# A change to a kernel

A Trainium2 kernel in Tile for eight cores. Each change is traced through the code before it is run; then its result is given, and at the end why.

## The inputs

From the reference program:

~~~python
D_MODEL = 1024
BATCH = 1
SEQ = 256
DEPTH = 2
GLA_HEADS = 4
GLA_DK = 128
GLA_DV = 128
GLA_LOWRANK = 16
GLA_GATE_NORM = 16.0
GLA_CHUNK = 64
MOBA_HEADS = 8
MOBA_HD = 64
MOBA_BLOCK = 256
MOBA_TOPK = 3
MOBA_QCHUNK = 64
ROPE_THETA = 10000.0
MLSTM_HEADS = 4
MLSTM_DQK = 64
MLSTM_DV = 128
MLSTM_CHUNK = 64
MLSTM_CONV = 4
D_FF = 4 * D_MODEL
N_BRANCH = 3
EPS = 1e-6
GLA_K = GLA_HEADS * GLA_DK
GLA_V = GLA_HEADS * GLA_DV
MOBA_W = MOBA_HEADS * MOBA_HD
MLSTM_QK = MLSTM_HEADS * MLSTM_DQK
MLSTM_V = MLSTM_HEADS * MLSTM_DV
IN_SPLITS = (GLA_K, GLA_K, GLA_V, GLA_V, GLA_LOWRANK,
             MOBA_W, MOBA_W, MOBA_W,
             MLSTM_QK, MLSTM_QK, MLSTM_V, MLSTM_V, MLSTM_HEADS, MLSTM_HEADS,
             N_BRANCH * D_MODEL)
D_IN = sum(IN_SPLITS)
kernel_name = "hybrid_gla_moba_mlstm_block"
_drawn_inputs = setup_float32
def setup_float32(seed: int = 0) -> dict:
    key = jax.random.key(0)
    ks = jax.random.split(key, 24)
    def nrm(k, shape, fan_in):
        return jax.random.normal(k, shape, jnp.float32) * (fan_in ** -0.5)
    def gain(k, shape):
        return 1.0 + 0.02 * jax.random.normal(k, shape, jnp.float32)
    f_bias = (jnp.linspace(3.0, 6.0, MLSTM_HEADS, dtype=jnp.float32)[None, :]
              + 0.1 * jax.random.normal(ks[10], (DEPTH, MLSTM_HEADS), jnp.float32))
    return {
        "x": jax.random.normal(ks[0], (BATCH, SEQ, D_MODEL), jnp.float32),
        "norm1_g": gain(ks[1], (DEPTH, D_MODEL)),
        "w_in": nrm(ks[2], (DEPTH, D_MODEL, D_IN), D_MODEL),
        "gla_a_up": nrm(ks[3], (DEPTH, GLA_LOWRANK, GLA_K), GLA_LOWRANK),
        "gla_a_b": 0.02 * jax.random.normal(ks[4], (DEPTH, GLA_K), jnp.float32),
        "gla_norm_g": gain(ks[5], (DEPTH, GLA_DV)),
        "moba_qn_g": gain(ks[6], (DEPTH, MOBA_HD)),
        "moba_kn_g": gain(ks[7], (DEPTH, MOBA_HD)),
        "mlstm_conv_w": nrm(ks[8], (DEPTH, MLSTM_CONV, 2 * MLSTM_QK), MLSTM_CONV),
        "mlstm_i_b": 0.1 * jax.random.normal(ks[9], (DEPTH, MLSTM_HEADS), jnp.float32),
        "mlstm_f_b": f_bias,
        "mlstm_norm_g": gain(ks[11], (DEPTH, MLSTM_DV)),
        "gate_b": 0.02 * jax.random.normal(ks[12], (DEPTH, N_BRANCH * D_MODEL), jnp.float32),
        "w_br_gla": nrm(ks[13], (DEPTH, GLA_V, D_MODEL), GLA_V),
        "w_br_moba": nrm(ks[14], (DEPTH, MOBA_W, D_MODEL), MOBA_W),
        "w_br_mlstm": nrm(ks[15], (DEPTH, MLSTM_V, D_MODEL), MLSTM_V),
        "w_out": nrm(ks[16], (DEPTH, D_MODEL, D_MODEL), D_MODEL),
        "norm2_g": gain(ks[17], (DEPTH, D_MODEL)),
        "w_ff1": nrm(ks[18], (DEPTH, D_MODEL, D_FF), D_MODEL),
        "w_ff2": nrm(ks[19], (DEPTH, D_FF, D_MODEL), D_FF),
    }
def setup_float32(seed=0):
    import zlib
    import numpy as np
    out = dict(_drawn_inputs(seed))
    spreads = {}
    factors = {'gla_a_b': 8.0,
     'gla_norm_g': 6.367,
     'moba_qn_g': 8.0,
     'moba_kn_g': 8.0,
     'mlstm_i_b': 8.0,
     'mlstm_norm_g': 7.184,
     'gate_b': 8.0}
    for name, (base, spread) in spreads.items():
        noise = np.random.default_rng([zlib.crc32(name.encode()), seed]).standard_normal(out[name].shape)
        drawn = base * np.exp(spread * noise) if base else spread * noise
        out[name] = __import__('jax').numpy.asarray(drawn.astype(out[name].dtype))
    for name, factor in factors.items():
        out[name] = (out[name] * factor).astype(out[name].dtype)
    return out
def setup_inputs():
    return {k: jnp.asarray(v).astype(jnp.bfloat16) for k, v in setup_float32(0).items()}
~~~

## The kernel

This version passes the check below. Parts that the changes do not touch are left out, as marked.

~~~python
import math
import numpy as np
import ml_dtypes
from concourse import bass, mybir
BF = mybir.dt.bfloat16
F32 = mybir.dt.float32
F32R = mybir.dt.float32r
AF = mybir.ActivationFunctionType
OP = mybir.AluOpType
AX = mybir.AxisListType
GR = [list(range(8))]
C8 = ("core_a", "core_b", "hbm")
EPS = 1e-6
NW = 321
SYNC = mybir.DependencyInfo(mybir.DependencyClass.Sync, mybir.DependencyReason.DATA)
def input_shard_spec():
    return {
        "w_br_gla": (None, None, C8),
        "w_br_moba": (None, None, C8),
        "w_br_mlstm": (None, None, C8),
        "w_out": (None, None, C8),
        "w_ff1": (None, None, C8),
# ... lines 23 to 25 left out
    cst = np.zeros((8, 128, 20), np.float32)
# ... lines 27 to 34 left out
        rows = np.zeros(128)
# ... lines 36 to 76 left out
def kernel(tc, ins, outs):
# ... lines 78 to 89 left out
    ET = mybir.EngineType
# ... lines 91 to 96 left out
    ):
        def ps(name, dt=F32):
            return pp.tile([128, 512 if dt == F32 else 1024], dt, tag="bank", name=name)
        def wt(shape, dt, name):
            return wp.tile(shape, dt, name=name)
        def at(shape, dt, name):
            return ap.tile(shape, dt, name=name)
        W = [dict() for _ in range(2)]
        w_in = ins["w_in"]
        def win(l, c0, n):
            return w_in[l][:, bass.ds(c0, n)].rearrange("(k p) n -> p k n", p=128)
# ... lines 108 to 145 left out
        def load_gate(l, eng):
            w = W[l]
            return [eng.dma_start(out=w["gate"][:, :, br, :], in_=win(l, own + 5144 + br * 1024, 128)) for br in (0, 2, 1)]
# ... lines 149 to 156 left out
        def load_f1(l, eng, zs):
            src = ins["w_ff1"][l].rearrange("(k p) n -> p k n", p=128)
            return [eng.dma_start(out=W[l]["f1"][:, 2 * z:2 * z + 2], in_=src[:, 2 * z:2 * z + 2]) for z in zs]
        def load_f2(l, eng, zs):
            src = ins["w_ff2"][l].rearrange("(k p) n -> p k n", p=128)
            return [eng.dma_start(out=W[l]["f2"][:, :, c * 256:c * 256 + 256], in_=src[:, :, c * 256:c * 256 + 256]) for c in zs]
        def after(dmas, event):
            for dma in dmas:
                tc.add_manual_dep(dma.ins, event.ins.name, SYNC, reason="paced prefetch")
        sy = nc.sync
        xtok = wt([128, 2, 1024], BF, "xtok")
        idb = wt([128, 128], BF, "idb")
# ... lines 169 to 185 left out
        cst = wt([128, 152], F32, "cst")
# ... lines 187 to 224 left out
        up = pk[:, 4, :]
# ... lines 226 to 229 left out
        v.memset(zer[:], 0.0)
        onesf = wt([128, 1], F32, "onesf")
        v.memset(onesf[:], 1.0)
        rqk = wt([128, 2, 4, 64], F32R, "rqk")
        v.memset(rqk[:].bitcast(F32), 0.0)
        mhalf = wt([128, 4], F32, "mhalf")
        v.memset(mhalf[:], -0.5)
        qs = wt([128, 260], BF, "qs")
        ks = wt([128, 260], BF, "ks")
        v.memset(qs[:], 0.0)
        v.memset(ks[:], 0.0)
        va = wt([128, 2, 130], BF, "va")
# ... lines 242 to 246 left out
        def table(func):
            s.activation(dum2[:], dum[:], func)
        wbank = pwm.tile([128, 256], F32, name="wbank")
        def warm(n):
            for _ in range(n):
                pe.matmul(wbank[:], lhsT=onesb[:], rhs=zer[:], start=True, stop=True)
# ... lines 253 to 285 left out
        xT = at([128, 2, 8, 128], BF, "xT")
# ... lines 287 to 295 left out
        rh = at([128, 2], F32, "rh")
        rg = at([128, 2], F32, "rg")
# ... lines 298 to 324 left out
        rows = {}
# ... lines 326 to 352 left out
        cv = [dict(), dict()]
# ... lines 354 to 363 left out
        def setup_conv(l, eng):
            d, col = cv[l], rows["conv"]
            cw = wt([128, 8], F32, f"cw{l}")
            eng.tensor_scalar(out=cw[:, 0:4], in0=col[:, l * 4:l * 4 + 4], scalar1=cst[:, 5:6], scalar2=None, op0=OP.mult)
            eng.tensor_scalar(out=cw[:, 4:8], in0=col[:, 8 + l * 4:12 + l * 4], scalar1=cst[:, 7:8], scalar2=None, op0=OP.mult)
            eng.tensor_tensor(out=cw[:, 3:4], in0=cw[:, 3:4], in1=cst[:, 6:7], op=OP.add)
            eng.tensor_tensor(out=cw[:, 7:8], in0=cw[:, 7:8], in1=cst[:, 8:9], op=OP.add)
            dg = wt([128, 8, 128], BF, f"dg{l}")
            d["dg"] = dg
            def build(ts, e):
                for t in ts:
                    if e is s:
                        s.activation(dg[:, t, :], idb[:], AF.Copy, scale=cw[:, t:t + 1])
                        continue
                    e.tensor_scalar(out=dg[:, t, :], in0=idb[:], scalar1=cw[:, t:t + 1], scalar2=None, op0=OP.mult)
            d["build"] = build
        def setup_rope(l):
            d = cv[l]
            TC = wt([128, 2, 2, 64], F32, f"TC{l}")
            TS = wt([128, 2, 2, 64], F32, f"TS{l}")
            gq = rows["b"][:, l, :].rearrange("p (w e) -> p w e", w=2)
            e = g
            e.tensor_tensor(
                out=TC[:].rearrange("p b w (h f) -> p b (w h) f", h=2),
                in0=rope[:, :, 0:1, :].to_broadcast([128, 2, 4, 32]),
                in1=rows["b"][:, l:l + 1, :].rearrange("p o (w f) -> p o w f", f=32).to_broadcast([128, 2, 4, 32]),
                op=OP.mult)
            for b in range(2):
                for h in range(2):
                    hs = slice(h * 32, h * 32 + 32)
                    e.tensor_tensor(out=TS[:, b, :, hs], in0=rope[:, b, 1 + h:2 + h, :].to_broadcast([128, 2, 32]), in1=gq[:, :, 32 - h * 32:64 - h * 32], op=OP.mult)
            d["TC"], d["TS"] = TC, TS
        def setup_rest(l, e):
            d, col = cv[l], rows["r"]
            hb = wt([128, 3], F32, f"hb{l}")
            e.tensor_scalar(out=hb[:], in0=col[:, 2 + 3 * l:5 + 3 * l], scalar1=0.5, scalar2=None, op0=OP.mult)
            d["hb"] = hb
            g2h = wt([128, 1], F32, f"g2h{l}")
            e.tensor_scalar(out=g2h[:], in0=col[:, l:1 + l], scalar1=0.5, scalar2=None, op0=OP.mult)
            d["g2h"] = g2h
            d["g2"] = col[:, l:1 + l]
            gn = wt([128, 2], F32, f"gn{l}")
            e.tensor_scalar(out=gn[:, 0:1], in0=col[:, 8 + l:9 + l], scalar1=cst[:, 3:4], scalar2=0.5, op0=OP.mult, op1=OP.mult)
            e.tensor_scalar(out=gn[:, 1:2], in0=col[:, 10 + l:11 + l], scalar1=cst[:, 4:5], scalar2=0.5, op0=OP.mult, op1=OP.mult)
            e.tensor_tensor(out=gn[:, 0:1], in0=gn[:, 0:1], in1=gn[:, 1:2], op=OP.add)
            d["gn"] = gn[:, 0:1]
# ... lines 410 to 412 left out
        def open_cc(outs_, sems, stream):
            cm = tc.collective(replica_groups=GR, shared_outs=outs_, sems=sems, stream=stream)
            return cm, cm.__enter__()
        def send(cc, z, dst, src, pattern="R p f -> S p R f", a2a=False, **kw):
            kw["rearrange" if a2a else "repeat"] = pattern
            return cc.remote_dma_broadcast_einops(dst, src, remote_sem=cc.sems[z], **kw)
        for l in range(2):
# ... lines 420 to 429 left out
            def proj(p, o, wk, k0=0, k1=8):
                for k in range(k0, k1):
                    pe.matmul(p[:, o:o + 256], lhsT=wk(k), rhs=xT[:, :, k, :], start=(k == 0), stop=(k == 7))
# ... lines 433 to 445 left out
            if l == 0:
                rows_a()
                rows_conv()
                rows_b()
                warm(4)
                setup_gate(0)
                setup_rope(0)
            for b in range(2):
                p = ps(f"pQ{l}{b}")
# ... lines 455 to 463 left out
                    pe.matmul(pG[:, b * 129:b * 129 + 129], lhsT=xT[:, b, k, :], rhs=w["tok"][:, k, 192:321], start=(k == 0), stop=(k == 7))
                if l == 1 and b == 0:
                    incs = pend1()
            TC, TS = d["TC"], d["TS"]
            def rot_a(b, e):
                e.tensor_tensor(out=ro2[:, b, :, 0:32], in0=qkv[:, b, 0:2, 32:64], in1=TS[:, b, :, 0:32], op=OP.mult)
                e.tensor_tensor(out=ro2[:, b, :, 32:64], in0=qkv[:, b, 0:2, 0:32], in1=TS[:, b, :, 32:64], op=OP.mult)
                e.tensor_tensor(out=ro1[:, b], in0=qkv[:, b, 0:2, :], in1=TC[:, b], op=OP.mult)
            def rot_b(b, e):
                e.tensor_tensor(out=rqk[:, b, 0, :], in0=ro1[:, b, 0, :], in1=ro2[:, b, 0, :], op=OP.add)
                e.tensor_tensor(out=rk[:, b, :], in0=ro1[:, b, 1, :], in1=ro2[:, b, 1, :], op=OP.add)
            def norms():
                v.tensor_scalar(out=erm[:], in0=rm[:], scalar1=EPS, scalar2=None, op0=OP.mult)
                v.tensor_tensor(out=ss[:], in0=ss[:], in1=erm[:].rearrange("p (b o) -> p b o", o=1).to_broadcast([128, 2, 2]), op=OP.add)
                g.tensor_tensor(out=rn[:].rearrange("p b w -> p (b w)"), in0=ss[:].rearrange("p b w -> p (b w)"), in1=mhalf[:], op=OP.pow)
            if l == 1:
                rot_a(0, v)
                rot_b(0, v)
                st = pend2(incs)
                rpow = rowscale()
                after(load_gate(1, sy) + load_mid(1, sy) + load_f1(1, sy, range(2)), rpow)
                rot_a(1, v)
                norms()
                rowhalf()
            else:
                setup_conv(0, v)
                d["build"](range(8), v)
                rot_a(0, g)
                rot_b(0, g)
            cmY, ccY = open_cc([yall[:, 0], yall[:, 1], yMall[:]], 3, "y")
            for b in range(2):
                v.scalar_tensor_tensor(out=y[:, b, :], in0=pG[:, b * 129:b * 129 + 129], scalar=rf[:, b:b + 1], in1=d["yb"][:], op0=OP.mult, op1=OP.add)
                s.activation(sp[:, b, :], y[:, b, 0:128], AF.Softplus)
            table(AF.Exp)
            if l == 0:
                norms()
                rot_a(1, v)
            rot_b(1, v)
            pk_ = ps(f"pk{l}")
            proj(pk_, 0, lambda k: w["k"][:, k, :], 0, 4)
            rrow, prb = row_mm(r, "r")
            v.tensor_copy(rrow[:], prb[:, 0:256])
            proj(pk_, 0, lambda k: w["k"][:, k, :], 4, 8)
            pq_ = ps(f"pq{l}")
            proj(pq_, 0, lambda k: w["q"][:, k, :], 0, 4)
            for b in range(2):
                v.tensor_scalar(out=rqk[:, b, 2, :], in0=rk[:, b, :], scalar1=rn[:, b, 1:2], scalar2=None, op0=OP.mult)
            v.tensor_tensor(out=ks[:, 3:259], in0=pk_[:, 0:256], in1=rrow[:], op=OP.mult)
            pM = ps(f"pM{l}")
            pe.matmul(pM[:, 256:257], lhsT=tri[:, 0, :], rhs=sp[:, 0, 0:1], start=True, stop=True)
            pe.matmul(pM[:, 257:258], lhsT=onesb[:], rhs=sp[:, 0, 0:1], start=True, stop=False)
            pe.matmul(pM[:, 257:258], lhsT=tri[:, 0, :], rhs=sp[:, 1, 0:1], start=False, stop=True)
# ... lines 516 to 522 left out
            ur = at([128, 2], F32R, "ur")
            bpc = at([128, 2], F32, "bpc")
            v.tensor_scalar(out=bpc[:], in0=pM[:, 256:258], scalar1=cst[:, 4:5], scalar2=None, op0=OP.mult)
            v.tensor_tensor(out=ur[:], in0=bpc[:], in1=y[:, :, 128], op=OP.add)
            v.tensor_tensor(out=u[:], in0=bpc[:], in1=y[:, :, 128], op=OP.add)
            v.tensor_tensor(out=qs[:, 3:259], in0=pq_[:, 0:256], in1=rrow[:], op=OP.mult)
            for b in range(2):
                pe.matmul(pM[:, b * 128:(b + 1) * 128], lhsT=ur[:, b:b + 1].to_broadcast([128, 128]), rhs=idf[:], start=True, stop=True)
            M = at([128, 256], F32, "M")
            v.tensor_tensor_scan(out=M[:], data0=pM[:, 0:256], data1=zer[:], initial=0.0, op0=OP.max, op1=OP.max)
            pT = []
            for i in range(2):
                pT.append(ps(f"pT{'qk'[i]}{l}"))
                for b in range(2):
                    pe.matmul(pT[i][:, b * 128:b * 128 + 128], lhsT=rqk[:, b, 2 * i:2 * i + 2, :].rearrange("p a e -> p (a e)"), rhs=idf[:], start=True, stop=True)
            pck = ps(f"pck{l}")
            for t in range(4):
                pe.matmul(pck[:, 0:256], lhsT=d["dg"][:, 4 + t, :], rhs=ks[:, t:t + 256], start=(t == 0), stop=(t == 3))
            pcq = ps(f"pcq{l}")
            for t in range(4):
                pe.matmul(pcq[:, 0:256], lhsT=d["dg"][:, t, :], rhs=qs[:, t:t + 256], start=(t == 0), stop=(t == 3))
            qkT = at([64, 512], F32R, "qkT")
            ek = at([128, 256], F32, "ek")
            eq = at([128, 256], F32, "eq")
            ecc = at([128, 1], F32, "ecc")
# ... lines 548 to 559 left out
            pe.matmul(pA2[:, 256:384], lhsT=qkT[:, 128:256], rhs=qkT[:, 384:512], start=False, stop=True)
            DM = at([128, 2, 128], F32, "DM")
            for b in range(2):
                g.tensor_tensor(out=DM[:, b, :], in0=M[:, b * 128:(b + 1) * 128], in1=up, op=OP.add)
            for b in range(2):
                g.tensor_scalar(out=mv[:, b, :], in0=qkv[:, b, 2, :], scalar1=rf[:, b:b + 1], scalar2=None, op0=OP.mult)
            D = at([128, 384], F32, "D")
            s.activation(D[:, 128:256], M[:, 128:256], AF.Exp, scale=-1.0, bias=u[:, 0:1])
            for b in range(2):
                s.activation(D[:, b * 256:b * 256 + 128], DM[:, b, :], AF.Exp, scale=-1.0, bias=u[:, b:b + 1])
            qd = at([128, 256], BF, "qd")
            qx = at([128, 128], BF, "qx")
            nm = at([128, 2], F32, "nm")
            nmr = at([128, 2], F32, "nmr")
            v.tensor_tensor(out=qd[:], in0=pcq[:, 0:256], in1=eq[:], op=OP.mult)
            v.tensor_scalar(out=qx[:], in0=qd[:, 128:256], scalar1=ecc[:], scalar2=None, op0=OP.mult)
            v.tensor_reduce(out=nm[:, 0:1], in_=pA2[:, 0:128], axis=AX.X, op=OP.max, negate=True)
            v.tensor_reduce(out=nm[:, 1:2], in_=pA2[:, 128:384], axis=AX.X, op=OP.max, negate=True)
            v.tensor_tensor(out=nmr[:], in0=nm[:], in1=rn[:, :, 0], op=OP.mult)
            pS = ps(f"pS{l}")
            pe.matmul(pS[:, 0:128], lhsT=kd[:, 0:128], rhs=qd[:, 0:128], start=True, stop=True)
            pe.matmul(pS[:, 256:384], lhsT=kd[:, 128:256], rhs=qd[:, 128:256], start=True, stop=True)
            pe.matmul(pS[:, 128:256], lhsT=kd[:, 0:128], rhs=qx[:], start=True, stop=True)
            pV = []
            def pvproj(b, o):
                for k in range(8):
                    pe.matmul(pV[b][:, o:o + 128], lhsT=xT[:, b, k, :], rhs=w["vg"][:, k, o:o + 128], start=(k == 0), stop=(k == 7))
            for b in range(2):
                pV.append(ps(f"pV{l}{b}"))
                pvproj(b, 0)
            pmc = ps(f"pmc{l}")
            for b in range(2):
                pe.matmul(pmc[:, b:b + 1], lhsT=M[0:1, b * 128:(b + 1) * 128], rhs=onesf[0:1, 0:1], start=True, stop=True)
            G = at([128, 2, 128], F32, "G")
            th = at([128, 2, 128], F32, "th")
            em = at([128, 2], F32, "em")
            em2 = at([128, 2], F32, "em2")
            P = at([128, 384], BF, "P")
# ... lines 598 to 603 left out
            osq = at([128, 2, 128], BF, "osq")
            dgm = at([128, 2, 128], BF, "dgm")
            def graw(b):
                v.tensor_scalar(out=G[:, b, :], in0=pV[b][:, 128:256], scalar1=rg[:, b:b + 1], scalar2=cst[:, 4:5], op0=OP.mult, op1=OP.add)
            v.tensor_tensor(out=P[:], in0=pS[:, 0:384], in1=D[:], op=OP.mult)
            for b in range(2):
                v.tensor_scalar(out=va[:, b, 0:128], in0=pV[b][:, 0:128], scalar1=rf[:, b:b + 1], scalar2=None, op0=OP.mult)
            v.tensor_tensor(out=em[:], in0=bpc[:], in1=pmc[:, 0:2], op=OP.subtract)
            s.activation(Pm[:, 0:128], pA2[:, 0:128], AF.Exp, scale=rn[:, 0, 0:1], bias=nmr[:, 0:1], accum_out=sm[:, 0:1])
            s.activation(Pm[:, 128:384], pA2[:, 128:384], AF.Exp, scale=rn[:, 1, 0:1], bias=nmr[:, 1:2], accum_out=sm[:, 1:2])
            s.activation(em2[:], em[:], AF.Exp, scale=2.0, bias=lneps[:])
            if l == 0:
                rows_r()
                setup_rest(0, g)
            v.reciprocal(out=sm[:], in_=sm[:])
            pe.matmul(pmc[:, 4:5], lhsT=P[:, 0:128], rhs=va[:, 0, 128:129], start=True, stop=True)
            pe.matmul(pmc[:, 5:6], lhsT=P[:, 128:256], rhs=va[:, 0, 128:129], start=True, stop=False)
            pe.matmul(pmc[:, 5:6], lhsT=P[:, 256:384], rhs=va[:, 1, 128:129], start=False, stop=True)
            pO = [ps(f"pO{l}0"), ps(f"pO{l}1")]
            pe.matmul(pO[0][:, 0:128], lhsT=P[:, 0:128], rhs=va[:, 0, 0:128], start=True, stop=True)
            pe.matmul(pO[1][:, 0:128], lhsT=P[:, 128:256], rhs=va[:, 0, 0:128], start=True, stop=False)
            pe.matmul(pO[1][:, 0:128], lhsT=P[:, 256:384], rhs=va[:, 1, 0:128], start=False, stop=True)
            for b in range(2):
                s.activation(osq[:, b, :], pO[b][:, 0:128], AF.Square, accum_out=ms[:, b:b + 1])
            v.tensor_scalar(out=dgm[:, 0, :], in0=idb[:], scalar1=sm[:, 0:1], scalar2=None, op0=OP.mult)
            v.tensor_copy(den[:], pmc[:, 4:6])
            v.tensor_scalar(out=dgm[:, 1, :], in0=idb[:], scalar1=sm[:, 1:2], scalar2=None, op0=OP.mult)
            v.scalar_tensor_tensor(out=de2[:], in0=den[:], scalar=EPS, in1=den[:], op0=OP.mult, op1=OP.mult)
            v.tensor_tensor(out=de2[:], in0=de2[:], in1=em2[:], op=OP.max)
            pvproj(0, 128)
            graw(0)
            v.scalar_tensor_tensor(out=de2[:], in0=ms[:], scalar=1.0 / 128, in1=de2[:], op0=OP.mult, op1=OP.add)
            g.tensor_tensor(out=rs[:], in0=de2[:], in1=mhalf[:, 0:2], op=OP.pow)
            s.activation(th[:, 0, :], pV[0][:, 128:256], AF.Tanh, scale=rh[:, 0:1])
            pP = ps(f"pP{l}")
            pe.matmul(pP[:, 0:128], lhsT=Pm[:, 0:128], rhs=dgm[:, 0, :], start=True, stop=True)
            pe.matmul(pP[:, 128:256], lhsT=Pm[:, 128:256], rhs=dgm[:, 1, :], start=True, stop=True)
            pe.matmul(pP[:, 256:384], lhsT=Pm[:, 256:384], rhs=dgm[:, 1, :], start=True, stop=True)
            PT = at([128, 384], BF, "PT")
            s.copy(PT[:], pP[:, 0:384])
            pvproj(1, 128)
            s.activation(th[:, 1, :], pV[1][:, 128:256], AF.Tanh, scale=rh[:, 1:2])
            tg = at([128, 3, 256], F32, "tg")
            def gproj(br, p=None, k0=0, k1=8):
                p = p or ps(f"pg{l}{br}")
                proj(p, 0, lambda k: w["gate"][:, k, br, :], k0, k1)
                return p
            def gevac(br, p):
                v.tensor_tensor(out=tg[:, br, :], in0=p[:, 0:256], in1=rrow[:], op=OP.mult)
                s.activation(tg[:, br, :], tg[:, br, :], AF.Tanh, scale=0.5, bias=d["hb"][:, br:br + 1])
            v.scalar_tensor_tensor(out=G[:, 0, :], in0=th[:, 0, :], scalar=1.0, in1=G[:, 0, :], op0=OP.add, op1=OP.mult)
            graw(1)
            v.scalar_tensor_tensor(out=G[:, 1, :], in0=th[:, 1, :], scalar=1.0, in1=G[:, 1, :], op0=OP.add, op1=OP.mult)
            yt = at([128, 2, 128], BF, "yt")
            yT = at([128, 256], BF, "yT")
            yM = at([64, 256], BF, "yM")
            pOm = ps(f"pOm{l}")
            pe.matmul(pOm[0:64, 0:128], lhsT=mv[:, 0, :], rhs=PT[:, 0:128], start=True, stop=True)
            pe.matmul(pOm[0:64, 128:256], lhsT=mv[:, 0, :], rhs=PT[:, 128:256], start=True, stop=False)
            pe.matmul(pOm[0:64, 128:256], lhsT=mv[:, 1, :], rhs=PT[:, 256:384], start=False, stop=True)
            s.copy(yM[:], pOm[0:64, 0:256])
            incm = send(ccY, 2, yMall[:], yM[:], "R (p k) f -> S (R p) k f", sizes={"k": 4})
            pg1 = gproj(1)
            for b in range(2):
                v.scalar_tensor_tensor(out=yt[:, b, :], in0=pO[b][:, 0:128], scalar=rs[:, b:b + 1], in1=G[:, b, :], op0=OP.mult, op1=OP.mult)
            for b in range(2):
# ... lines 670 to 710 left out
            for b in range(2):
                sl = slice(b * 128, (b + 1) * 128)
                v.scalar_tensor_tensor(out=mix[:, sl], in0=tg[:, 1, sl], scalar=1.0, in1=pbm[b][:, 0:128], op0=OP.add, op1=OP.mult)
            for b in range(2):
                sl = slice(b * 128, (b + 1) * 128)
                v.scalar_tensor_tensor(out=mt[:, sl], in0=tg[:, 0, sl], scalar=1.0, in1=pgl[b][:, 0:128], op0=OP.add, op1=OP.mult)
                v.scalar_tensor_tensor(out=mt2[:, sl], in0=tg[:, 2, sl], scalar=1.0, in1=pgl[b][:, 128:256], op0=OP.add, op1=OP.mult)
                v.tensor_tensor(out=mt[:, sl], in0=mt[:, sl], in1=mix[:, sl], op=OP.add)
                evm = v.tensor_tensor(out=mixb[:, sl], in0=mt[:, sl], in1=mt2[:, sl], op=OP.add)
                inc = send(ccX, b, mixall[:, b], mixb[:, sl], "R (p k) f -> S (R p) k f", sizes={"k": 8})
            if l == 0:
                after(load_f2(0, sy, range(2, 3)), evm)
            warm(10)
# ... lines 724 to 772 left out
            else:
                pieces = ((0, 0, 128), (1, 0, 64), (1, 64, 128))
                oall = [at([c1 - c0, 8, 128], BF, f"oall{z}") for z, (b, c0, c1) in enumerate(pieces)]
                cmF, ccF = open_cc([rec[:, 0], rec[:, 1]] + [o[:] for o in oall], 5, "f")
            hT = at([128, 2, 4, 128], BF, "hT")
            rl = at([128, 2, 4, 128], F32, "rl")
            rr = at([128, 2], F32R, "rr")
# ... lines 780 to 827 left out
                evp = ff2(1, z)
                if l == 0 and z == 1:
                    folded = fold_a(1)
            send(ccF, 1, rec[:, 1], part[:, 1], "R p S f -> S p R f", True)
            x3 = at([128, 256], F32, f"x3{l}")
            if l == 0:
                xg3 = at([128, 256], BF, "xg3")
                sqa = at([128, 256], BF, "sqa")
                for b in range(2):
                    sl = slice(b * 128, (b + 1) * 128)
                    ccF.wait_inc(ccF.sems[b], incF, acquire=[rec[:, b]])
                    p = ps(f"pr{l}{b}")
                    for k in range(8):
                        pe.matmul(p[:, 0:128], lhsT=idb[:], rhs=rec[:, b, k, :], start=(k == 0), stop=(k == 7))
                    v.tensor_tensor(out=x3[:, sl], in0=p[:, 0:128], in1=rrg[:, sl], op=OP.mult)
                    v.tensor_tensor(out=xg3[:, sl], in0=x3[:, sl], in1=x2g[:, sl], op=OP.add)
                    inc = send(ccF, b + 2, xTn[:, b], xg3[:, sl])
                    v.tensor_tensor(out=x3[:, sl], in0=p[:, 0:128], in1=rrrow[:, sl], op=OP.mult)
                    v.tensor_tensor(out=x3[:, sl], in0=x3[:, sl], in1=x2[:, sl], op=OP.add)
                    if b == 0:
                        fold_b(1, *folded)
# ... lines 849 to 864 left out
            else:
# ... lines 866 to 872 left out
                    x2t.append(t)
                for z, (b, c0, c1) in enumerate(pieces):
                    n = c1 - c0
                    if z < 2:
                        ccF.wait_inc(ccF.sems[b], incF, acquire=[rec[:, b]])
                    p = ps(f"pr{l}{z}")
                    for k in range(8):
                        pe.matmul(p[0:n, 0:128], lhsT=rec[:, b, k, c0:c1], rhs=idb[:], start=(k == 0), stop=(k == 7))
                    xz = at([n, 128], BF, f"xz{z}")
                    sc = rrm[:, 0:1] if z == 0 else rrc[:, z - 1:z]
                    evo = v.scalar_tensor_tensor(out=xz[:], in0=p[0:n, 0:128], scalar=sc, in1=x2t[z][:], op0=OP.mult, op1=OP.add)
                    inc = send(ccF, z + 2, oall[z][:], xz[:])
                    if z == 0:
                        warm(4)
                for z in range(3):
                    ccF.wait_inc(ccF.sems[z + 2], inc, acquire=[oall[z][:]])
                cmF.__exit__(None, None, None)
                for z, (b, c0, c1) in enumerate(pieces):
                    od = (sy if z != 1 else s).dma_start(out=out[0][b * 128 + c0:b * 128 + c1, :], in_=oall[z][:].rearrange("p r f -> p (r f)"))
# ... lines 892 to 894 left out
~~~

## The check

Each version is built for the chip and then run in the instruction-level simulator with its race detector on. The run must end, and the outputs must be finite and agree with the reference within bounds. A version can fail by a data race, a semaphore race, a deadlock, NaN or inf, wrong values, a read of memory that it has not written, or a refusal by the build. The simulator fills memory that was never written with NaN and refuses most reads of bytes that still belong to an earlier tile. Tile gives a tile its slot at its first write; tiles of one tag take their slots in the order in which the code first writes them, while other ready work may be reordered; a deadlock over slots is found when the kernel is built.

## Change 1, to the kernel above

~~~diff
--- before.py
+++ after.py
@@ -230,6 +230,8 @@
         v.memset(zer[:], 0.0)
         onesf = wt([128, 1], F32, "onesf")
         v.memset(onesf[:], 1.0)
+        onesr = wt([1, 1], F32R, "onesr")
+        v.tensor_copy(onesr[:], onesf[0:1, :])
         rqk = wt([128, 2, 4, 64], F32R, "rqk")
         v.memset(rqk[:].bitcast(F32), 0.0)
         mhalf = wt([128, 4], F32, "mhalf")
@@ -377,22 +379,26 @@
                         continue
                     e.tensor_scalar(out=dg[:, t, :], in0=idb[:], scalar1=cw[:, t:t + 1], scalar2=None, op0=OP.mult)
             d["build"] = build
-        def setup_rope(l):
-            d = cv[l]
+        def setup_tc(l):
             TC = wt([128, 2, 2, 64], F32, f"TC{l}")
-            TS = wt([128, 2, 2, 64], F32, f"TS{l}")
-            gq = rows["b"][:, l, :].rearrange("p (w e) -> p w e", w=2)
-            e = g
-            e.tensor_tensor(
+            cv[l]["TC"] = TC
+            (v if l == 0 else g).tensor_tensor(
                 out=TC[:].rearrange("p b w (h f) -> p b (w h) f", h=2),
                 in0=rope[:, :, 0:1, :].to_broadcast([128, 2, 4, 32]),
                 in1=rows["b"][:, l:l + 1, :].rearrange("p o (w f) -> p o w f", f=32).to_broadcast([128, 2, 4, 32]),
                 op=OP.mult)
+        def setup_rope(l):
+            d = cv[l]
+            TS = wt([128, 2, 2, 64], F32, f"TS{l}")
+            gq = rows["b"][:, l, :].rearrange("p (w e) -> p w e", w=2)
+            e = g
+            if l == 1:
+                setup_tc(1)
             for b in range(2):
                 for h in range(2):
                     hs = slice(h * 32, h * 32 + 32)
                     e.tensor_tensor(out=TS[:, b, :, hs], in0=rope[:, b, 1 + h:2 + h, :].to_broadcast([128, 2, 32]), in1=gq[:, :, 32 - h * 32:64 - h * 32], op=OP.mult)
-            d["TC"], d["TS"] = TC, TS
+            d["TS"] = TS
         def setup_rest(l, e):
             d, col = cv[l], rows["r"]
             hb = wt([128, 3], F32, f"hb{l}")
@@ -448,6 +454,9 @@
                 rows_conv()
                 rows_b()
                 warm(4)
+                setup_conv(0, v)
+                d["build"](range(4), s)
+                d["build"](range(4, 8), v)
                 setup_gate(0)
                 setup_rope(0)
             for b in range(2):
@@ -464,17 +473,31 @@
                     pe.matmul(pG[:, b * 129:b * 129 + 129], lhsT=xT[:, b, k, :], rhs=w["tok"][:, k, 192:321], start=(k == 0), stop=(k == 7))
                 if l == 1 and b == 0:
                     incs = pend1()
+                if l == 0 and b == 0:
+                    v.scalar_tensor_tensor(out=y[:, 0, :], in0=pG[:, 0:129], scalar=rf[:, 0:1], in1=d["yb"][:], op0=OP.mult, op1=OP.add)
+                    setup_tc(0)
             TC, TS = d["TC"], d["TS"]
             def rot_a(b, e):
+                rot_s(b, e)
+                rot_c(b, e)
+            def rot_s(b, e):
                 e.tensor_tensor(out=ro2[:, b, :, 0:32], in0=qkv[:, b, 0:2, 32:64], in1=TS[:, b, :, 0:32], op=OP.mult)
                 e.tensor_tensor(out=ro2[:, b, :, 32:64], in0=qkv[:, b, 0:2, 0:32], in1=TS[:, b, :, 32:64], op=OP.mult)
+            def rot_c(b, e):
                 e.tensor_tensor(out=ro1[:, b], in0=qkv[:, b, 0:2, :], in1=TC[:, b], op=OP.mult)
             def rot_b(b, e):
                 e.tensor_tensor(out=rqk[:, b, 0, :], in0=ro1[:, b, 0, :], in1=ro2[:, b, 0, :], op=OP.add)
                 e.tensor_tensor(out=rk[:, b, :], in0=ro1[:, b, 1, :], in1=ro2[:, b, 1, :], op=OP.add)
-            def norms():
+            def ynorm(b0=0):
+                for b in range(2):
+                    if b >= b0:
+                        v.scalar_tensor_tensor(out=y[:, b, :], in0=pG[:, b * 129:b * 129 + 129], scalar=rf[:, b:b + 1], in1=d["yb"][:], op0=OP.mult, op1=OP.add)
+                    s.activation(sp[:, b, :], y[:, b, 0:128], AF.Softplus)
+            def erms():
                 v.tensor_scalar(out=erm[:], in0=rm[:], scalar1=EPS, scalar2=None, op0=OP.mult)
+            def sums():
                 v.tensor_tensor(out=ss[:], in0=ss[:], in1=erm[:].rearrange("p (b o) -> p b o", o=1).to_broadcast([128, 2, 2]), op=OP.add)
+            def rnpow():
                 g.tensor_tensor(out=rn[:].rearrange("p b w -> p (b w)"), in0=ss[:].rearrange("p b w -> p (b w)"), in1=mhalf[:], op=OP.pow)
             if l == 1:
                 rot_a(0, v)
@@ -482,23 +505,23 @@
                 st = pend2(incs)
                 rpow = rowscale()
                 after(load_gate(1, sy) + load_mid(1, sy) + load_f1(1, sy, range(2)), rpow)
-                rot_a(1, v)
-                norms()
+                erms()
+                rot_s(1, v)
+                sums()
+                rot_c(1, v)
+                ynorm()
+                table(AF.Exp)
+                rnpow()
                 rowhalf()
             else:
-                setup_conv(0, v)
-                d["build"](range(8), v)
-                rot_a(0, g)
-                rot_b(0, g)
+                erms()
+                ynorm(1)
+                table(AF.Exp)
+                sums()
+                rot_a(1, g)
+                rot_b(1, g)
+                rnpow()
             cmY, ccY = open_cc([yall[:, 0], yall[:, 1], yMall[:]], 3, "y")
-            for b in range(2):
-                v.scalar_tensor_tensor(out=y[:, b, :], in0=pG[:, b * 129:b * 129 + 129], scalar=rf[:, b:b + 1], in1=d["yb"][:], op0=OP.mult, op1=OP.add)
-                s.activation(sp[:, b, :], y[:, b, 0:128], AF.Softplus)
-            table(AF.Exp)
-            if l == 0:
-                norms()
-                rot_a(1, v)
-            rot_b(1, v)
             pk_ = ps(f"pk{l}")
             proj(pk_, 0, lambda k: w["k"][:, k, :], 0, 4)
             rrow, prb = row_mm(r, "r")
@@ -506,9 +529,18 @@
             proj(pk_, 0, lambda k: w["k"][:, k, :], 4, 8)
             pq_ = ps(f"pq{l}")
             proj(pq_, 0, lambda k: w["q"][:, k, :], 0, 4)
-            for b in range(2):
-                v.tensor_scalar(out=rqk[:, b, 2, :], in0=rk[:, b, :], scalar1=rn[:, b, 1:2], scalar2=None, op0=OP.mult)
+            def rqscale():
+                for b in range(2):
+                    v.tensor_scalar(out=rqk[:, b, 2, :], in0=rk[:, b, :], scalar1=rn[:, b, 1:2], scalar2=None, op0=OP.mult)
+            if l == 1:
+                rot_b(1, v)
+            else:
+                rot_s(0, v)
             v.tensor_tensor(out=ks[:, 3:259], in0=pk_[:, 0:256], in1=rrow[:], op=OP.mult)
+            if l == 1:
+                rqscale()
+            else:
+                rot_c(0, v)
             pM = ps(f"pM{l}")
             pe.matmul(pM[:, 256:257], lhsT=tri[:, 0, :], rhs=sp[:, 0, 0:1], start=True, stop=True)
             pe.matmul(pM[:, 257:258], lhsT=onesb[:], rhs=sp[:, 0, 0:1], start=True, stop=False)
@@ -523,24 +555,35 @@
             ur = at([128, 2], F32R, "ur")
             bpc = at([128, 2], F32, "bpc")
             v.tensor_scalar(out=bpc[:], in0=pM[:, 256:258], scalar1=cst[:, 4:5], scalar2=None, op0=OP.mult)
+            if l == 0:
+                rot_b(0, v)
             v.tensor_tensor(out=ur[:], in0=bpc[:], in1=y[:, :, 128], op=OP.add)
             v.tensor_tensor(out=u[:], in0=bpc[:], in1=y[:, :, 128], op=OP.add)
             v.tensor_tensor(out=qs[:, 3:259], in0=pq_[:, 0:256], in1=rrow[:], op=OP.mult)
             for b in range(2):
                 pe.matmul(pM[:, b * 128:(b + 1) * 128], lhsT=ur[:, b:b + 1].to_broadcast([128, 128]), rhs=idf[:], start=True, stop=True)
-            M = at([128, 256], F32, "M")
+            if l == 0:
+                rqscale()
+            M = at([128, 256], F32R, "M")
+            Mf = M[:].bitcast(F32)
             v.tensor_tensor_scan(out=M[:], data0=pM[:, 0:256], data1=zer[:], initial=0.0, op0=OP.max, op1=OP.max)
+            pck = ps(f"pck{l}")
+            for t in range(4):
+                pe.matmul(pck[:, 0:256], lhsT=d["dg"][:, 4 + t, :], rhs=ks[:, t:t + 256], start=(t == 0), stop=(t == 3))
             pT = []
             for i in range(2):
                 pT.append(ps(f"pT{'qk'[i]}{l}"))
                 for b in range(2):
                     pe.matmul(pT[i][:, b * 128:b * 128 + 128], lhsT=rqk[:, b, 2 * i:2 * i + 2, :].rearrange("p a e -> p (a e)"), rhs=idf[:], start=True, stop=True)
-            pck = ps(f"pck{l}")
-            for t in range(4):
-                pe.matmul(pck[:, 0:256], lhsT=d["dg"][:, 4 + t, :], rhs=ks[:, t:t + 256], start=(t == 0), stop=(t == 3))
             pcq = ps(f"pcq{l}")
             for t in range(4):
                 pe.matmul(pcq[:, 0:256], lhsT=d["dg"][:, t, :], rhs=qs[:, t:t + 256], start=(t == 0), stop=(t == 3))
+            pV = []
+            def pvproj(b, o, k0=0, k1=8):
+                for k in range(k0, k1):
+                    pe.matmul(pV[b][:, o:o + 128], lhsT=xT[:, b, k, :], rhs=w["vg"][:, k, o:o + 128], start=(k == 0), stop=(k == 7))
+            pV.append(ps(f"pV{l}0"))
+            pvproj(0, 0, 0, 8 if l == 0 else 3)
             qkT = at([64, 512], F32R, "qkT")
             ek = at([128, 256], F32, "ek")
             eq = at([128, 256], F32, "eq")
@@ -560,11 +603,11 @@
             pe.matmul(pA2[:, 256:384], lhsT=qkT[:, 128:256], rhs=qkT[:, 384:512], start=False, stop=True)
             DM = at([128, 2, 128], F32, "DM")
             for b in range(2):
-                g.tensor_tensor(out=DM[:, b, :], in0=M[:, b * 128:(b + 1) * 128], in1=up, op=OP.add)
+                g.tensor_tensor(out=DM[:, b, :], in0=Mf[:, b * 128:(b + 1) * 128], in1=up, op=OP.add)
             for b in range(2):
                 g.tensor_scalar(out=mv[:, b, :], in0=qkv[:, b, 2, :], scalar1=rf[:, b:b + 1], scalar2=None, op0=OP.mult)
             D = at([128, 384], F32, "D")
-            s.activation(D[:, 128:256], M[:, 128:256], AF.Exp, scale=-1.0, bias=u[:, 0:1])
+            s.activation(D[:, 128:256], Mf[:, 128:256], AF.Exp, scale=-1.0, bias=u[:, 0:1])
             for b in range(2):
                 s.activation(D[:, b * 256:b * 256 + 128], DM[:, b, :], AF.Exp, scale=-1.0, bias=u[:, b:b + 1])
             qd = at([128, 256], BF, "qd")
@@ -572,7 +615,7 @@
             nm = at([128, 2], F32, "nm")
             nmr = at([128, 2], F32, "nmr")
             v.tensor_tensor(out=qd[:], in0=pcq[:, 0:256], in1=eq[:], op=OP.mult)
-            v.tensor_scalar(out=qx[:], in0=qd[:, 128:256], scalar1=ecc[:], scalar2=None, op0=OP.mult)
+            v.scalar_tensor_tensor(out=qx[:], in0=pcq[:, 128:256], scalar=ecc[:], in1=eq[:, 128:256], op0=OP.mult, op1=OP.mult)
             v.tensor_reduce(out=nm[:, 0:1], in_=pA2[:, 0:128], axis=AX.X, op=OP.max, negate=True)
             v.tensor_reduce(out=nm[:, 1:2], in_=pA2[:, 128:384], axis=AX.X, op=OP.max, negate=True)
             v.tensor_tensor(out=nmr[:], in0=nm[:], in1=rn[:, :, 0], op=OP.mult)
@@ -580,16 +623,14 @@
             pe.matmul(pS[:, 0:128], lhsT=kd[:, 0:128], rhs=qd[:, 0:128], start=True, stop=True)
             pe.matmul(pS[:, 256:384], lhsT=kd[:, 128:256], rhs=qd[:, 128:256], start=True, stop=True)
             pe.matmul(pS[:, 128:256], lhsT=kd[:, 0:128], rhs=qx[:], start=True, stop=True)
-            pV = []
-            def pvproj(b, o):
-                for k in range(8):
-                    pe.matmul(pV[b][:, o:o + 128], lhsT=xT[:, b, k, :], rhs=w["vg"][:, k, o:o + 128], start=(k == 0), stop=(k == 7))
-            for b in range(2):
-                pV.append(ps(f"pV{l}{b}"))
-                pvproj(b, 0)
+            if l == 1:
+                pvproj(0, 0, 3, 8)
+            pV.append(ps(f"pV{l}1"))
+            pvproj(1, 0)
             pmc = ps(f"pmc{l}")
             for b in range(2):
-                pe.matmul(pmc[:, b:b + 1], lhsT=M[0:1, b * 128:(b + 1) * 128], rhs=onesf[0:1, 0:1], start=True, stop=True)
+                pe.matmul(pmc[:, b:b + 1], lhsT=M[0:1, b * 128:(b + 1) * 128], rhs=onesr[0:1, 0:1], start=True, stop=True)
+            pvproj(0, 128)
             G = at([128, 2, 128], F32, "G")
             th = at([128, 2, 128], F32, "th")
             em = at([128, 2], F32, "em")
@@ -611,11 +652,13 @@
             v.tensor_tensor(out=em[:], in0=bpc[:], in1=pmc[:, 0:2], op=OP.subtract)
             s.activation(Pm[:, 0:128], pA2[:, 0:128], AF.Exp, scale=rn[:, 0, 0:1], bias=nmr[:, 0:1], accum_out=sm[:, 0:1])
             s.activation(Pm[:, 128:384], pA2[:, 128:384], AF.Exp, scale=rn[:, 1, 0:1], bias=nmr[:, 1:2], accum_out=sm[:, 1:2])
+            s.activation(th[:, 0, :], pV[0][:, 128:256], AF.Tanh, scale=rh[:, 0:1])
             s.activation(em2[:], em[:], AF.Exp, scale=2.0, bias=lneps[:])
             if l == 0:
                 rows_r()
                 setup_rest(0, g)
             v.reciprocal(out=sm[:], in_=sm[:])
+            graw(0)
             pe.matmul(pmc[:, 4:5], lhsT=P[:, 0:128], rhs=va[:, 0, 128:129], start=True, stop=True)
             pe.matmul(pmc[:, 5:6], lhsT=P[:, 128:256], rhs=va[:, 0, 128:129], start=True, stop=False)
             pe.matmul(pmc[:, 5:6], lhsT=P[:, 256:384], rhs=va[:, 1, 128:129], start=False, stop=True)
@@ -630,18 +673,16 @@
             v.tensor_scalar(out=dgm[:, 1, :], in0=idb[:], scalar1=sm[:, 1:2], scalar2=None, op0=OP.mult)
             v.scalar_tensor_tensor(out=de2[:], in0=den[:], scalar=EPS, in1=den[:], op0=OP.mult, op1=OP.mult)
             v.tensor_tensor(out=de2[:], in0=de2[:], in1=em2[:], op=OP.max)
-            pvproj(0, 128)
-            graw(0)
+            pvproj(1, 128)
             v.scalar_tensor_tensor(out=de2[:], in0=ms[:], scalar=1.0 / 128, in1=de2[:], op0=OP.mult, op1=OP.add)
             g.tensor_tensor(out=rs[:], in0=de2[:], in1=mhalf[:, 0:2], op=OP.pow)
-            s.activation(th[:, 0, :], pV[0][:, 128:256], AF.Tanh, scale=rh[:, 0:1])
+            graw(1)
             pP = ps(f"pP{l}")
             pe.matmul(pP[:, 0:128], lhsT=Pm[:, 0:128], rhs=dgm[:, 0, :], start=True, stop=True)
             pe.matmul(pP[:, 128:256], lhsT=Pm[:, 128:256], rhs=dgm[:, 1, :], start=True, stop=True)
             pe.matmul(pP[:, 256:384], lhsT=Pm[:, 256:384], rhs=dgm[:, 1, :], start=True, stop=True)
             PT = at([128, 384], BF, "PT")
             s.copy(PT[:], pP[:, 0:384])
-            pvproj(1, 128)
             s.activation(th[:, 1, :], pV[1][:, 128:256], AF.Tanh, scale=rh[:, 1:2])
             tg = at([128, 3, 256], F32, "tg")
             def gproj(br, p=None, k0=0, k1=8):
@@ -652,18 +693,18 @@
                 v.tensor_tensor(out=tg[:, br, :], in0=p[:, 0:256], in1=rrow[:], op=OP.mult)
                 s.activation(tg[:, br, :], tg[:, br, :], AF.Tanh, scale=0.5, bias=d["hb"][:, br:br + 1])
             v.scalar_tensor_tensor(out=G[:, 0, :], in0=th[:, 0, :], scalar=1.0, in1=G[:, 0, :], op0=OP.add, op1=OP.mult)
-            graw(1)
             v.scalar_tensor_tensor(out=G[:, 1, :], in0=th[:, 1, :], scalar=1.0, in1=G[:, 1, :], op0=OP.add, op1=OP.mult)
             yt = at([128, 2, 128], BF, "yt")
             yT = at([128, 256], BF, "yT")
             yM = at([64, 256], BF, "yM")
+            pg1 = gproj(1, None, 0, 5)
             pOm = ps(f"pOm{l}")
             pe.matmul(pOm[0:64, 0:128], lhsT=mv[:, 0, :], rhs=PT[:, 0:128], start=True, stop=True)
             pe.matmul(pOm[0:64, 128:256], lhsT=mv[:, 0, :], rhs=PT[:, 128:256], start=True, stop=False)
             pe.matmul(pOm[0:64, 128:256], lhsT=mv[:, 1, :], rhs=PT[:, 256:384], start=False, stop=True)
+            gproj(1, pg1, 5, 8)
             s.copy(yM[:], pOm[0:64, 0:256])
             incm = send(ccY, 2, yMall[:], yM[:], "R (p k) f -> S (R p) k f", sizes={"k": 4})
-            pg1 = gproj(1)
             for b in range(2):
                 v.scalar_tensor_tensor(out=yt[:, b, :], in0=pO[b][:, 0:128], scalar=rs[:, b:b + 1], in1=G[:, b, :], op0=OP.mult, op1=OP.mult)
             for b in range(2):
@@ -711,13 +752,21 @@
             for b in range(2):
                 sl = slice(b * 128, (b + 1) * 128)
                 v.scalar_tensor_tensor(out=mix[:, sl], in0=tg[:, 1, sl], scalar=1.0, in1=pbm[b][:, 0:128], op0=OP.add, op1=OP.mult)
-            for b in range(2):
-                sl = slice(b * 128, (b + 1) * 128)
-                v.scalar_tensor_tensor(out=mt[:, sl], in0=tg[:, 0, sl], scalar=1.0, in1=pgl[b][:, 0:128], op0=OP.add, op1=OP.mult)
-                v.scalar_tensor_tensor(out=mt2[:, sl], in0=tg[:, 2, sl], scalar=1.0, in1=pgl[b][:, 128:256], op0=OP.add, op1=OP.mult)
-                v.tensor_tensor(out=mt[:, sl], in0=mt[:, sl], in1=mix[:, sl], op=OP.add)
-                evm = v.tensor_tensor(out=mixb[:, sl], in0=mt[:, sl], in1=mt2[:, sl], op=OP.add)
-                inc = send(ccX, b, mixall[:, b], mixb[:, sl], "R (p k) f -> S (R p) k f", sizes={"k": 8})
+            mg = at([128, 2, 2, 128], F32, "mg")
+            def mprod2(b):
+                v.scalar_tensor_tensor(out=mg[:, b], in0=tg[:, 0:3:2, b * 128:(b + 1) * 128], scalar=1.0, in1=pgl[b][:, 0:256].rearrange("p (w f) -> p w f", w=2), op0=OP.add, op1=OP.mult)
+            def madd1(b):
+                v.tensor_tensor(out=mt[:, b * 128:(b + 1) * 128], in0=mg[:, b, 0, :], in1=mix[:, b * 128:(b + 1) * 128], op=OP.add)
+            def madd2(b):
+                e = v.tensor_tensor(out=mixb[:, b * 128:(b + 1) * 128], in0=mt[:, b * 128:(b + 1) * 128], in1=mg[:, b, 1, :], op=OP.add)
+                send(ccX, b, mixall[:, b], mixb[:, b * 128:(b + 1) * 128], "R (p k) f -> S (R p) k f", sizes={"k": 8})
+                return e
+            mprod2(0)
+            madd1(0)
+            madd2(0)
+            mprod2(1)
+            madd1(1)
+            evm = madd2(1)
             if l == 0:
                 after(load_f2(0, sy, range(2, 3)), evm)
             warm(10)
@@ -773,7 +822,7 @@
             else:
                 pieces = ((0, 0, 128), (1, 0, 64), (1, 64, 128))
                 oall = [at([c1 - c0, 8, 128], BF, f"oall{z}") for z, (b, c0, c1) in enumerate(pieces)]
-                cmF, ccF = open_cc([rec[:, 0], rec[:, 1]] + [o[:] for o in oall], 5, "f")
+                cmF, ccF = open_cc([rec[:, 0], rec[0:64, 1], rec[64:128, 1]] + [o[:] for o in oall], 6, "f")
             hT = at([128, 2, 4, 128], BF, "hT")
             rl = at([128, 2, 4, 128], F32, "rl")
             rr = at([128, 2], F32R, "rr")
@@ -828,21 +877,27 @@
                 evp = ff2(1, z)
                 if l == 0 and z == 1:
                     folded = fold_a(1)
-            send(ccF, 1, rec[:, 1], part[:, 1], "R p S f -> S p R f", True)
+            if l == 0:
+                send(ccF, 1, rec[:, 1], part[:, 1], "R p S f -> S p R f", True)
+            else:
+                for h in range(2):
+                    hs = slice(h * 64, h * 64 + 64)
+                    send(ccF, 1 + h, rec[hs, 1], part[hs, 1], "R p S f -> S p R f", True)
             x3 = at([128, 256], F32, f"x3{l}")
             if l == 0:
                 xg3 = at([128, 256], BF, "xg3")
                 sqa = at([128, 256], BF, "sqa")
+                x3g = at([128, 256], F32, "x3g")
                 for b in range(2):
                     sl = slice(b * 128, (b + 1) * 128)
                     ccF.wait_inc(ccF.sems[b], incF, acquire=[rec[:, b]])
                     p = ps(f"pr{l}{b}")
                     for k in range(8):
                         pe.matmul(p[:, 0:128], lhsT=idb[:], rhs=rec[:, b, k, :], start=(k == 0), stop=(k == 7))
-                    v.tensor_tensor(out=x3[:, sl], in0=p[:, 0:128], in1=rrg[:, sl], op=OP.mult)
-                    v.tensor_tensor(out=xg3[:, sl], in0=x3[:, sl], in1=x2g[:, sl], op=OP.add)
+                    v.tensor_tensor(out=x3g[:, sl], in0=p[:, 0:128], in1=rrg[:, sl], op=OP.mult)
+                    v.tensor_tensor(out=x3[:, sl], in0=p[:, 0:128], in1=rrrow[:, sl], op=OP.mult)
+                    v.tensor_tensor(out=xg3[:, sl], in0=x3g[:, sl], in1=x2g[:, sl], op=OP.add)
                     inc = send(ccF, b + 2, xTn[:, b], xg3[:, sl])
-                    v.tensor_tensor(out=x3[:, sl], in0=p[:, 0:128], in1=rrrow[:, sl], op=OP.mult)
                     v.tensor_tensor(out=x3[:, sl], in0=x3[:, sl], in1=x2[:, sl], op=OP.add)
                     if b == 0:
                         fold_b(1, *folded)
@@ -873,19 +928,29 @@
                     x2t.append(t)
                 for z, (b, c0, c1) in enumerate(pieces):
                     n = c1 - c0
-                    if z < 2:
-                        ccF.wait_inc(ccF.sems[b], incF, acquire=[rec[:, b]])
-                    p = ps(f"pr{l}{z}")
-                    for k in range(8):
-                        pe.matmul(p[0:n, 0:128], lhsT=rec[:, b, k, c0:c1], rhs=idb[:], start=(k == 0), stop=(k == 7))
+                    if z == 0:
+                        ccF.wait_inc(ccF.sems[0], incF, acquire=[rec[:, 0]])
+                        p = ps(f"pr{l}0")
+                        for k in range(8):
+                            pe.matmul(p[0:n, 0:128], lhsT=rec[:, b, k, c0:c1], rhs=idb[:], start=(k == 0), stop=(k == 7))
+                    elif z == 1:
+                        pr1 = [ps(f"pr{l}1"), ps(f"pr{l}2")]
+                        for h in range(2):
+                            hs = slice(h * 64, h * 64 + 64)
+                            ccF.wait_inc(ccF.sems[1 + h], incF, acquire=[rec[hs, 1]])
+                            for t in range(2):
+                                for k in range(8):
+                                    pe.matmul(pr1[t][0:64, hs], lhsT=rec[hs, 1, k, t * 64:t * 64 + 64], rhs=idb[hs, hs], start=(k == 0), stop=(k == 7))
+                    if z:
+                        p = pr1[z - 1]
                     xz = at([n, 128], BF, f"xz{z}")
                     sc = rrm[:, 0:1] if z == 0 else rrc[:, z - 1:z]
                     evo = v.scalar_tensor_tensor(out=xz[:], in0=p[0:n, 0:128], scalar=sc, in1=x2t[z][:], op0=OP.mult, op1=OP.add)
-                    inc = send(ccF, z + 2, oall[z][:], xz[:])
+                    inc = send(ccF, z + 3, oall[z][:], xz[:])
                     if z == 0:
                         warm(4)
                 for z in range(3):
-                    ccF.wait_inc(ccF.sems[z + 2], inc, acquire=[oall[z][:]])
+                    ccF.wait_inc(ccF.sems[z + 3], inc, acquire=[oall[z][:]])
                 cmF.__exit__(None, None, None)
                 for z, (b, c0, c1) in enumerate(pieces):
                     od = (sy if z != 1 else s).dma_start(out=out[0][b * 128 + c0:b * 128 + c1, :], in_=oall[z][:].rearrange("p r f -> p (r f)"))
~~~

### Trace

1. Hunks in order.
- `onesr` [1,1] F32R, copied from `onesf`.
- `setup_rope` is split: `setup_tc` writes `TC`, on `v` for l=0.
- `setup_conv(0)` and the `dg` builds move up, half to `s`.
- At l=0, b=0, `y[:, 0]` is written early from `pG`.
- Rotation, `ynorm`, `sums` and `rnpow` are reordered. `rqscale` is split out.
- `M` becomes F32R with view `Mf`. `pck` goes before `pT`, and `pV0` goes before `pA2`.
- `qx` comes from `pcq`. `pvproj`, `graw`, `th` and `gproj(1)` move.
- `mg` replaces `mt2`. `send` now sits in `madd2`, and `inc` is no longer assigned there.
- `cmF` at l=1 has 6 semaphores, with `rec[:,1]` in halves.
- `x3g` is new. The last reduction uses `pr1`, two banks, K=64.

2. `onesr` is written by `v.tensor_copy(onesr[:], onesf[0:1, :])` right after the memset of `onesf`. The matmul `lhsT=M[0:1, ...]`, `rhs=onesr[0:1, 0:1]` has both operands F32R, K=1, output [128,1]. `M` is written under F32R by the scan; `DM` and `D` read the same bytes through `Mf`. All consumers see the same values, and the scan's input came through F32R matmuls on `ur`. The Trainium skill does not say anything against one F32R column.

3. Is `TC` written before use at l=0? `setup_tc(0)` runs inside the b loop, before `TC, TS = d["TC"], d["TS"]`, and `rows_b()` comes before the loop. `TS` is set by `setup_rope(0)`. For l=1, `setup_rope(1)` calls `setup_tc(1)`. Closed, taking `d` as `cv[l]`, whose binding is left out.

4. Early `y[:, 0]` reads `pG[:, 0:129]` after all eight b=0 matmuls. The b=1 group then uses columns 129 to 257 of the same bank; its start clears bits, not data. Tile orders the engines on the bank. `ynorm(1)` writes only b=1 and runs Softplus for both b. `setup_gate` and the writer of `rf` are left out.

5. Rotation at l=0: `rot_a(1, g)`, `rot_b(1, g)`, then on `v` `rot_s(0)`, `rot_c(0)`, `rot_b(0)`, then `rqscale`. Both halves of `rk` and `rn` precede `rqscale`, which precedes `pT`. At l=1: `rot_s(1)`, `sums`, `rot_c(1)`, later `rot_b(1, v)`, then `rqscale`. `erms` precedes `sums`, which precedes `rnpow`, in both branches. Every operand has its writer.

6. Could the bank slots form a cycle? First writes now run `pk`, `prb`, `pq`, `pM`, `pck`, `pTq`, `pTk`, `pcq`, `pV0`, `pA2`, `pS`, `pV1`, `pmc`, `pO0`, `pO1`, `pP`, `pg1`, `pOm` (some lines between are left out). At `pmc` the necessary live ones are `pV0`, `pA2`, `pS`, `pV1`, `pmc`: five. At the `pO` pair, at most seven before `pA2` and `pS` drain, and their readers (`P`, `Pm`) do not need `pO`. At `pOm`: `pV0`, `pV1`, `pO0`, `pO1`, `pP`, `pg1`, `pOm`, with `th[:, 0]` and `graw(0)` free to release `pV0`. No wait points forward on the printed lines.

7. Split `pvproj(0, 0, 0, 3)`, then `(0, 0, 3, 8)` at l=1: start only at k=0, and no other group opens in `pV0` between. `pvproj(0, 128)` begins after it has closed. `graw(1)` on `v` waits for `pvproj(1, 128)`, which needs only the earlier `va[:, 1]` read of that bank. `gproj(1, None, 0, 5)` and `(…, 5, 8)` straddle `pOm` in another bank. These hold.

8. `mprod2`: `tg[:, 0:3:2, ...]` is [128,2,128], branches 0 and 2. `pgl[b][:, 0:256]` viewed (w f) gives columns 0–127 for branch 0 and 128–255 for branch 2, as before. There is one PSUM input, which is legal. `inc` is dropped here; whether lines 724 to 772 read it is unseen, and an earlier binding may exist in lines 670 to 710. No verdict rests on that.

9. Semaphores at l=1: sends use 0, then `1 + h` = 1, 2, then `z + 3` = 3, 4, 5; waits match and six are opened. Does a 64-partition send earn `incF`? The earlier code waited with one `inc` on pieces of 128 and of 64 partitions, so the count did not follow partitions. The `acquire` ranges equal the opened outputs. Matched.

10. `x3g` and `x3`: `xg3` reads `x3g`, and the sum reads `x3`; both have writers just above.

11. `pr1` by hand. h=0: `rec[0:64, 1, k, 0:64]` by `idb[0:64, 0:64]` into `pr1[0][0:64, 0:64]`, k=0..7; then t=1 into `pr1[1][0:64, 0:64]`. h=1: `rec[64:128, ...]` by `idb[64:128, 64:128]` into `pr1[0][0:64, 64:128]`, then `pr1[1]`. The values are right: token rows, feature columns. The h=1 start clears only bits of a closed group.

12. Which part of the array do they use? K=64 from partition 0 is row tile 0; K=64 from partition 64 is row tile 64. Both write partitions 0–63 of the same bank, `pr1[0]` and again `pr1[1]`. The Trainium skill's PSUM page states that different row tiles may not access one bank at the same time, that software must synchronise them, and that two such writes to one bank × quadrant raise the collision. Disjoint columns do not help.

13. Does a line order them? The `wait_inc` on `sems[1 + h]` concerns arriving data, not completion of the h=0 matmuls. Between two TensorE instructions Tile gives queue order only, which does not suffice across row tiles. Eight matmuls into the other bank lie between, so on the chip the overlap in one bank is unlikely, and the TensorE page says matmuls complete in program order. That is distance rather than a semaphore; a detector that works by ordering sees two unordered writes to a bank, one that works by time may not.

14. Weighing: every other place closes or rests on unseen lines. The two row tiles writing each `pr1` bank are the one printed violation, met at the end of l=1. The forecast is a data race of the PSUM bank kind, with real doubt because of the spacing and program order.

Verdict before the run: it fails with a data race (chance of passing: 46 in 100).

### Result

The version failed with a data race.

~~~text
concourse.bass_interp.WorkerRaceCondition: Worker process crashed during simulation: 1 (exit code 1), 2 (exit code 1), 3 (exit code 1), 4 (exit code 1), 6 (exit code 1), 7 (exit code 1), 8 (exit code 1)
Worker 1 raised bass_rust.PsumBankConflict: PSUM bank conflict (core 0): PE WRITE(pr11_1774) and the earlier PE WRITE(pr11_1774) both use PSUM bank 1, partitions 0-31, and nothing orders them: the earlier instruction is PE instruction #1559 and engine PE is only synchronized with PE instructions through #1516. PSUM collision: two Tensor Engine matmuls from different row tiles (stationary operands at SBUF partitions 0 and 64, tiling mode 64x64) write the same PSUM bank quadrant (partitions 0-63 and 0-63) without ordering. The PE array runs different row tiles of one tiling mode concurrently; on [cut]
Prior Instruction I-1784 :  PE Matmult out=[dt.float32@pr11_1774_set:[[512, 64], [1, 64]]] in=[dt.bfloat16@idb_135_set:[[128, 64], [1, 64]], dt.bfloat16@rec_1564_set+1920:[[2048, 64], [1, 64]]] start_tensor_calc=False stop_tensor_calc=True tile_size=(64, 64) tile_position=(0, 0) ldweights=False  layer=timed_kernel
Current Instruction I-1794 :  PE Matmult out=[dt.float32@pr11_1774_set+64:[[512, 64], [1, 64]]] in=[dt.bfloat16@idb_135_set+8256:[[128, 64], [1, 64]], dt.bfloat16@rec_1564_set+132096:[[2048, 64], [1, 64]]] start_tensor_calc=True stop_tensor_calc=False tile_size=(64, 64) tile_position=(64, 0) ldweights=False  layer=timed_kernel
Prior Instruction Traceback:
File "kernel.py", line 943, in kernel
pe.matmul(pr1[t][0:64, hs], lhsT=rec[hs, 1, k, t * 64:t * 64 + 64], rhs=idb[hs, hs], start=(k == 0), stop=(k == 7))
~~~

## Trying a fix

Step 12 found it. I-1784 is h=0, t=0, k=7 at `tile_position=(0, 0)`; I-1794 is h=1, t=0, k=0 at `(64, 0)`. Both write `pr11`, partitions 0-63. Each row tile can be given its own bank: `h` then indexes `pr1`, and each half needs its own evacuation.

~~~diff
--- before.py
+++ after.py
@@ -941,10 +941,13 @@
                             for t in range(2):
                                 for k in range(8):
-                                    pe.matmul(pr1[t][0:64, hs], lhsT=rec[hs, 1, k, t * 64:t * 64 + 64], rhs=idb[hs, hs], start=(k == 0), stop=(k == 7))
-                    if z:
-                        p = pr1[z - 1]
+                                    pe.matmul(pr1[h][0:64, t * 64:t * 64 + 64], lhsT=rec[hs, 1, k, t * 64:t * 64 + 64], rhs=idb[hs, hs], start=(k == 0), stop=(k == 7))
                     xz = at([n, 128], BF, f"xz{z}")
                     sc = rrm[:, 0:1] if z == 0 else rrc[:, z - 1:z]
-                    evo = v.scalar_tensor_tensor(out=xz[:], in0=p[0:n, 0:128], scalar=sc, in1=x2t[z][:], op0=OP.mult, op1=OP.add)
+                    if z == 0:
+                        evo = v.scalar_tensor_tensor(out=xz[:], in0=p[0:n, 0:128], scalar=sc, in1=x2t[z][:], op0=OP.mult, op1=OP.add)
+                    else:
+                        for h in range(2):
+                            hs = slice(h * 64, h * 64 + 64)
+                            evo = v.scalar_tensor_tensor(out=xz[:, hs], in0=pr1[h][0:n, c0:c1], scalar=sc, in1=x2t[z][:, hs], op0=OP.mult, op1=OP.add)
                     inc = send(ccF, z + 3, oall[z][:], xz[:])
                     if z == 0:
~~~

Row tile 0 now writes only `pr1[0]` and row tile 64 only `pr1[1]`, so no bank takes both, and the number of banks stays two. The token halves lie at columns `c0:c1`, and the two evacuations fill all 128 columns of `xz` before its send. Each later start falls on a closed group. A wrong value or a race over semaphores after this point could still have been hidden; the rest of the tail traces cleanly, so a pass is expected. Chance of passing: 84 in 100.

The patched version was refused by the build.

~~~text
(Matmult: I-558)Source Kernel "test_kernel:timed_kernel"File "kernel.py",line 632 [INTERNAL_ERROR] [NCC_IXCG864] ISA check failed - Please open a support ticket at https:/issues/new. You may also be able to obtain more information using the 'XLA_IR_DEBUG' and 'XLA_HLO_DEBUG' environment variables.
~~~

### A second try, on top of the first

The bank conflict is no longer reported, and another fault that it hid now shows: the build refuses I-558 at line 632. Counting from the hunk header `+623`, with `pmc = ps(...)` on line 630, line 632 is `pe.matmul(pmc[:, b:b + 1], lhsT=M[0:1, ...], rhs=onesr[0:1, 0:1], ...)`. The first patch touches only later lines. The message names no rule. Change 1 turned both operands of this matmul from F32 into F32R, with one moving and one output column; the printed one-column matmuls on `P` and `va` are BF, and the other printed F32R matmuls write 128 columns. A rule against one F32R column is therefore the likely cause. The F32 form passed before. With that form restored, nothing needs `onesr` or an F32R `M`, so those declarations go back too.

~~~diff
--- before.py
+++ after.py
@@ -231,6 +231,4 @@
         onesf = wt([128, 1], F32, "onesf")
         v.memset(onesf[:], 1.0)
-        onesr = wt([1, 1], F32R, "onesr")
-        v.tensor_copy(onesr[:], onesf[0:1, :])
         rqk = wt([128, 2, 4, 64], F32R, "rqk")
         v.memset(rqk[:].bitcast(F32), 0.0)
@@ -565,6 +563,6 @@
             if l == 0:
                 rqscale()
-            M = at([128, 256], F32R, "M")
-            Mf = M[:].bitcast(F32)
+            M = at([128, 256], F32, "M")
+            Mf = M[:]
             v.tensor_tensor_scan(out=M[:], data0=pM[:, 0:256], data1=zer[:], initial=0.0, op0=OP.max, op1=OP.max)
             pck = ps(f"pck{l}")
@@ -630,5 +628,5 @@
             pmc = ps(f"pmc{l}")
             for b in range(2):
-                pe.matmul(pmc[:, b:b + 1], lhsT=M[0:1, b * 128:(b + 1) * 128], rhs=onesr[0:1, 0:1], start=True, stop=True)
+                pe.matmul(pmc[:, b:b + 1], lhsT=M[0:1, b * 128:(b + 1) * 128], rhs=onesf[0:1, 0:1], start=True, stop=True)
             pvproj(0, 128)
             G = at([128, 2, 128], F32, "G")
~~~

The matmul of line 632 is again the F32 one that the first kernel built with, and `Mf` still names the same bytes for `DM` and `D`. `M` keeps its size, and the freed `onesr` only gives space back. No order of instructions changes except for the missing copy. A further refusal could stand behind this one, for instance at the 64-row matmuls into `pr1`, but their form is ordinary BF, so a pass is likely. Chance of passing: 87 in 100.

The patched version passed the check.

The run confirms that one row tile per bank satisfies the detector and that the F32 matmul builds; the patched version was not run on a chip. The patch cures both faults. It gives up the F32R form of `M` and of its `pmc` matmuls, and the evacuation of piece z = 1 now also waits for the t=1 matmuls of h=1, which share `pr1[1]`. The three F32R edits were undone together, so the one-column rule stays an inference.

## Why change 1 failed

The Trainium skill's PSUM page decides the first fault: different row tiles may not access one bank at the same time, and software must order them. Disjoint columns do not help, and `ccF.wait_inc` executes nothing by default; it holds the accesses of `rec[hs, 1]` until the data arrive.

Before the change each piece was one K=128 group over all of `rec[:, b, k, c0:c1]`, so no second row tile existed.

The second fault is a refusal by the build of the matmul with `rhs=onesr[0:1, 0:1]`, F32R on both sides with one moving column. The message gives only a failed ISA check, so that an F32R matmul may not have one column is inferred; what the runs show is that the F32 form on `onesf` builds.

On a chip an overlap of two row tiles in one bank × quadrant is measured to raise the collision or give wrong sums, but eight matmuls of t=1 lie between; whether this pair overlaps was not run.

The trace in hindsight. Step 12 decided the first result, and step 13 rightly closed off `wait_inc` and queue order. The result settles step 13's doubt about the detector: it judges by order, reporting that "nothing orders them" despite the eight matmuls between. The message reaches only `pr11`; the same pattern on `pr1[1]` was not reported. Overlap on a chip stays open.

Step 2 looked at the matmul that the build later refused, noted both operands F32R and one output column, and let it through. Step 14 therefore counted one violation too few: the two row tiles were not the only fault on printed lines.

Steps 3, 4, 6 and 8 lean in part on left-out lines (the binding of `d`, the writer of `rf`, lines between bank uses, later readers of `inc`). The patched version keeps the dropped `inc` of step 8 and passes, so that change did no harm that the check sees.

To carry over. When a K=128 reduction is split into partition halves so that it can start on half the data, check which PSUM bank and partitions each half's matmuls write: operands starting at partitions 0 and 64 are different row tiles, and queue order alone does not let them share a bank × quadrant: give each its own bank, or put a wait between them. When a matmul's operands change dtype, check its shape anew as well: the build may refuse a one-column form that it took before.
